# A change to a kernel

A Trainium2 kernel in Tile. Each change is traced through the code before it is run; then its result is given, and at the end why.

## The inputs

From the reference program:

~~~python
D_MODEL = 1024
BATCH = 1
SEQ = 512
DEPTH = 2
N_A = DEPTH // 2
N_B = DEPTH - N_A
PLE_DIM = 256
N_HEADS = 16
HEAD_DIM = 64
ROPE_DIM = 32
QK_DIM = HEAD_DIM + ROPE_DIM
Q_LORA = 384
KV_LORA = 256
MIX_WIDTH = N_HEADS * HEAD_DIM
MLA_IN = Q_LORA + KV_LORA + ROPE_DIM + MIX_WIDTH
SB_IN = 2 * MIX_WIDTH
ROPE_THETA = 10000.0
Q_BLOCK = 128
EPS = 1e-6
kernel_name = "yoco_mla_stickbreaking_hybrid"
_drawn_inputs = setup_inputs
def setup_inputs(seed: int = 0) -> dict:
    key = jax.random.key(seed)
    ks = jax.random.split(key, 24)
    def w(k, shape, fan_in):
        return jax.random.normal(k, shape, jnp.float32) * (fan_in ** -0.5)
    def gain(k, shape):
        return 1.0 + 0.02 * jax.random.normal(k, shape, jnp.float32)
    x = jax.random.normal(ks[0], (BATCH, SEQ, D_MODEL), jnp.float32)
    p = jax.random.normal(ks[1], (DEPTH, BATCH, SEQ, PLE_DIM), jnp.float32)
    offs = jax.random.randint(ks[2], (BATCH, 1), 0, 1024, dtype=jnp.int32)
    positions = offs + jnp.arange(SEQ, dtype=jnp.int32)[None, :]
    return {
        "x": x,
        "p": p,
        "positions": positions,
        "mla_ln_g": gain(ks[3], (N_A, D_MODEL)),
        "mla_w_in": w(ks[4], (N_A, D_MODEL, MLA_IN), D_MODEL),
        "mla_q_norm_g": gain(ks[5], (N_A, Q_LORA)),
        "mla_kv_norm_g": gain(ks[6], (N_A, KV_LORA)),
        "mla_w_q_up": w(ks[7], (N_A, Q_LORA, N_HEADS * QK_DIM), Q_LORA),
        "mla_w_kv_up": w(ks[8], (N_A, KV_LORA, N_HEADS * 2 * HEAD_DIM), KV_LORA),
        "mla_q_head_g": gain(ks[9], (N_A, QK_DIM)),
        "mla_k_head_g": gain(ks[10], (N_A, QK_DIM)),
        "mla_w_out": w(ks[11], (N_A, MIX_WIDTH, D_MODEL), MIX_WIDTH),
        "kv_ln_g": gain(ks[12], (D_MODEL,)),
        "w_kv_shared": w(ks[13], (D_MODEL, 2 * MIX_WIDTH), D_MODEL),
        "sb_ln_g": gain(ks[14], (N_B, D_MODEL)),
        "sb_w_in": w(ks[15], (N_B, D_MODEL, SB_IN), D_MODEL),
        "sb_w_out": w(ks[16], (N_B, MIX_WIDTH, D_MODEL), MIX_WIDTH),
        "ple_w_proj": w(ks[17], (DEPTH, PLE_DIM, D_MODEL), PLE_DIM),
        "ple_w_gate": w(ks[18], (DEPTH, D_MODEL, D_MODEL), D_MODEL),
    }
def setup_inputs(seed=0):
    import zlib
    import numpy as np
    out = dict(_drawn_inputs(seed))
    spreads = {}
    factors = {'mla_ln_g': 8.0,
     'mla_q_norm_g': 8.0,
     'mla_kv_norm_g': 8.0,
     'mla_q_head_g': 8.0,
     'mla_k_head_g': 8.0,
     'kv_ln_g': 8.0,
     'sb_ln_g': 8.0}
    for name, (base, spread) in spreads.items():
        noise = np.random.default_rng([zlib.crc32(name.encode()), seed]).standard_normal(out[name].shape)
        drawn = base * np.exp(spread * noise) if base else spread * noise
        out[name] = __import__('jax').numpy.asarray(drawn.astype(out[name].dtype))
    for name, factor in factors.items():
        out[name] = (out[name] * factor).astype(out[name].dtype)
    return out
~~~

## The kernel

This version passes the check below. Parts that the changes do not touch are left out, as marked.

~~~python
import concourse.bass as bass
from concourse import mybir
from concourse.masks import make_identity
F32 = mybir.dt.float32
F32R = mybir.dt.float32r
BF16 = mybir.dt.bfloat16
I32 = mybir.dt.int32
AF = mybir.ActivationFunctionType
ALU = mybir.AluOpType
AX = mybir.AxisListType
PSUM = bass.MemoryType.PSUM
DRAM = bass.MemoryType.DRAM
P = 128
S = 512
D = 1024
NK = D // P
NT = S // P
NH = 16
HD = 64
RD = 32
QK = HD + RD
QL = 384
KL = 256
GH = 4
NG = NH // GH
EPS = 1e-6
NEG = -1.0e30
NCOL = 29
C_LN, C_QN, C_KVN, C_KVLN, C_SBLN = 0, 8, 11, 13, 21
INV_FREQ = [1.0, 0.5623413324356079, 0.3162277638912201, 0.17782793939113617, 0.10000000149011612,
# ... lines 31 to 33 left out
PTC = 1664
def _two_pi_parts():
    import math
    rest = 2.0 * math.pi
    parts = []
    for _ in range(2):
        e = math.floor(math.log2(abs(rest)))
        q = 2.0 ** (e - 11)
        c = round(rest / q) * q
        parts.append(c)
        rest -= c
    parts.append(rest)
    return parts
def f32(ap):
    return ap.bitcast(F32)
def trunk_kernel(tc, A):
    from contextlib import ExitStack
    with ExitStack() as ctx:
        Trunk(ctx, tc, A).run()
class Trunk:
    def __init__(self, ctx, tc, A):
        self.tc, self.nc, self.A = tc, tc.nc, A
        self.cp = ctx.enter_context(tc.tile_pool(name="cp", bufs=1))
        self.sp = ctx.enter_context(tc.tile_pool(name="sp", bufs=1))
        self.pp = ctx.enter_context(tc.tile_pool(name="pp", bufs=1, space=PSUM))
        self.dp = ctx.enter_context(tc.tile_pool(name="dp", bufs=1, space=DRAM))
        self.n = 0
    BUFS = {"A": 8, "B": 10, "qk": 12, "gate": 8, "v": 2, "f": 7, "e": 4, "ws": 3, "wh": 2, "wl": 2, "R": 1,
            "sm": 16, "smg": 2, "g": 3, "s": 2, "t": 2, "o": 1}
    def t(self, shape, dt, tag):
        self.n += 1
        return self.sp.tile(shape, dt, tag=tag, name=f"{tag}{self.n}", bufs=self.BUFS[tag])
    def ps(self, shape, tag):
        self.n += 1
        return self.pp.tile(shape, F32, tag=tag, name=f"{tag}{self.n}", bufs=self.BUFS[tag])
    def const(self, shape, dt, name):
        return self.cp.tile(shape, dt, tag=name, name=name)
    def mm3(self, ps, wh, wl, xh, xl, first, last):
        mm = self.nc.tensor.matmul
        mm(ps, lhsT=wh, rhs=xl, start=first, stop=False)
        mm(ps, lhsT=wh, rhs=xh, start=False, stop=False)
        mm(ps, lhsT=wl, rhs=xh, start=False, stop=last)
    def split_w(self, src, shape, lo_engine=None):
        nc = self.nc
        wh = self.t(shape, F32R, "wh")
        wl = self.t(shape, F32R, "wl")
        nc.scalar.copy(out=wh, in_=src)
        (lo_engine or nc.gpsimd).tensor_tensor(out=wl, in0=src, in1=f32(wh), op=ALU.subtract)
        return wh, wl
    def load_w(self, src, shape):
        ws = self.t(shape, F32, "ws")
        self.nc.sync.dma_start(out=ws, in_=src)
        return ws
    def split_act(self, src, tag, scale=None, lo_engine=None):
        nc = self.nc
        if tag == "A":
            pair = self.t([P, 2, S], F32R, tag)
            hi, lo = pair[:, 0], pair[:, 1]
        else:
            hi, lo = [self.t([P, S], F32R, x) for x in ((tag, tag) if isinstance(tag, str) else tag)]
        if scale is None:
            nc.scalar.copy(out=hi, in_=src)
            (lo_engine or nc.vector).tensor_tensor(out=lo, in0=src, in1=f32(hi), op=ALU.subtract)
        else:
            nc.scalar.activation(hi, src, AF.Copy, scale=scale)
            nc.vector.scalar_tensor_tensor(out=lo, in0=src, scalar=scale, in1=f32(hi), op0=ALU.mult, op1=ALU.subtract)
        return hi, lo
    def gemm(self, w_dram, acts, evac, gain=None):
        for m in range(w_dram.shape[0]):
            self.gemm_chunk(w_dram[m], m, acts, evac, gain)
    def gemm_chunk(self, w_dram, m, acts, evac, gain=None):
        nc = self.nc
        nk = len(acts)
        ws = self.load_w(w_dram, [P, nk, P])
        lo_engine = None
        if gain is not None:
            nc.gpsimd.tensor_tensor(out=ws, in0=ws, in1=gain.unsqueeze(2).to_broadcast((P, nk, P)), op=ALU.mult)
            lo_engine = nc.vector
        wh, wl = self.split_w(ws, [P, nk, P], lo_engine)
        ps = self.ps([P, S], "g")
        for k in range(nk):
            xh, xl = acts[k]
            self.mm3(ps, wh[:, k], wl[:, k], xh, xl, k == 0, k == nk - 1)
        evac(m, ps)
    def row_of(self, col):
        nc = self.nc
        ps = self.ps([P, S], "o")
        for t in range(NT):
            nc.tensor.matmul(ps[:, t * P:(t + 1) * P], lhsT=col[:, t:t + 1].to_broadcast((P, P)), rhs=self.ident,
                             start=True, stop=True)
        r = self.t([P, S], F32, "R")
        nc.scalar.copy(out=r, in_=ps)
        return r
    def setup(self):
        nc, A = self.nc, self.A
        self.ident = self.const([P, P], F32, "ident")
        make_identity(nc, self.ident)
        self.identb = self.const([P, P], BF16, "identb")
        nc.vector.tensor_copy(out=self.identb, in_=self.ident)
        self.ones = self.const([P, P], F32, "ones")
        nc.vector.memset(self.ones, 1.0)
        self.mhalf = self.const([P, 1], F32, "mhalf")
        nc.vector.memset(self.mhalf, -0.5)
        self.mask = self.const([P, S], F32, "mask")
        nc.gpsimd.memset(self.mask, 0.0)
        nc.gpsimd.affine_select(out=self.mask[:, S - P:S], in_=self.mask[:, S - P:S], pattern=[[-1, P]],
                                compare_op=ALU.is_ge, fill=NEG, base=0, channel_multiplier=1)
        self.maskb = self.const([P, P], BF16, "maskb")
        nc.gpsimd.memset(self.maskb, 0.0)
        nc.gpsimd.affine_select(out=self.maskb, in_=self.maskb, pattern=[[-1, P]],
                                compare_op=ALU.is_ge, fill=NEG, base=-1, channel_multiplier=1)
        self.pt = []
        for i in range(2):
            pair = []
            for nm in "hl":
                t = self.const([P, PTC], F32R, f"pt{nm}{i}")
                nc.vector.memset(f32(t[:, 3 * 384 + 256:3 * 384 + 384]), 0.0)
                pair.append(t)
            self.pt.append(pair)
    def load_small(self):
        nc, A = self.nc, self.A
        self.hg = self.const([QK, 2], F32, "hg")
        nc.sync.dma_start(out=self.hg, in_=A["head_cols"])
        self.grow = self.const([P, 2 * RD], F32, "grow")
        nc.sync.dma_start(out=self.grow, in_=A["rope_gains"].to_broadcast((P, 2 * RD)))
        self.pos = self.const([P, NT], I32, "pos")
        nc.sync.dma_start(out=self.pos, in_=A["positions"])
    def rope_tables(self):
        nc = self.nc
        v = nc.vector
        H = RD // 2
        shp = [P, NT, H]
        inv = self.const([P, H], F32, "inv")
        for i, f in enumerate(INV_FREQ):
            nc.gpsimd.memset(inv[:, i:i + 1], f)
        posf = self.const([P, NT], F32, "posf")
        v.tensor_copy(out=posf, in_=self.pos)
        r = self.const(shp, F32, "ang")
        v.tensor_tensor(out=r, in0=posf.unsqueeze(2).to_broadcast(shp), in1=inv.unsqueeze(1).to_broadcast(shp),
                        op=ALU.mult)
        magic = 1.5 * 2.0 ** 23
        k = self.const(shp, F32, "turn")
        kh = self.const(shp, F32, "turnh")
        v.tensor_scalar(out=k, in0=r, scalar1=0.15915494309189535, scalar2=magic, op0=ALU.mult, op1=ALU.add)
        v.tensor_scalar(out=k, in0=k, scalar1=-magic, scalar2=None, op0=ALU.add)
        v.tensor_scalar(out=kh, in0=k, scalar1=1.0 / 2048, scalar2=magic, op0=ALU.mult, op1=ALU.add)
        v.tensor_scalar(out=kh, in0=kh, scalar1=-magic, scalar2=2048.0, op0=ALU.add, op1=ALU.mult)
        v.tensor_tensor(out=k, in0=k, in1=kh, op=ALU.subtract)
        for c in _two_pi_parts():
            for q in (kh, k):
                v.scalar_tensor_tensor(out=r, in0=q, scalar=-c, in1=r, op0=ALU.mult, op1=ALU.add)
        lim = 3.1415925
        v.tensor_scalar(out=r, in0=r, scalar1=lim, scalar2=-lim, op0=ALU.min, op1=ALU.max)
        cos, sin = k, kh
        nc.scalar.activation(sin, r, AF.Sin)
        v.scalar_tensor_tensor(out=r, in0=r, scalar=-1.0, in1=r, op0=ALU.mult, op1=ALU.max)
        v.tensor_scalar(out=r, in0=r, scalar1=-1.0, scalar2=1.5707963267948966, op0=ALU.mult, op1=ALU.add)
        nc.scalar.activation(cos, r, AF.Sin)
        self.tabs = []
        for i in range(2):
            ct = self.const([P, NT, RD], F32, f"ct{i}")
            st = self.const([P, NT, RD], F32, f"st{i}")
            g1 = self.grow[:, i * RD:i * RD + H].unsqueeze(1).to_broadcast(shp)
            g2 = self.grow[:, i * RD + H:(i + 1) * RD].unsqueeze(1).to_broadcast(shp)
            v.tensor_tensor(out=ct[:, :, 0:H], in0=cos, in1=g1, op=ALU.mult)
            v.tensor_tensor(out=ct[:, :, H:RD], in0=cos, in1=g2, op=ALU.mult)
            v.scalar_tensor_tensor(out=st[:, :, 0:H], in0=sin, scalar=-1.0, in1=g2, op0=ALU.mult, op1=ALU.mult)
            v.tensor_tensor(out=st[:, :, H:RD], in0=sin, in1=g1, op=ALU.mult)
            self.tabs.append((ct, st))
    def rope(self, out, x, ct, st):
        nc = self.nc
        H = RD // 2
        t1 = self.t(list(x.shape), F32, "f")
        if len(x.shape) == 4:
            ct, st = [a.unsqueeze(2).to_broadcast(x.shape) for a in (ct, st)]
        lo, hi = [(slice(None),) * (len(x.shape) - 1) + (q,) for q in (slice(0, H), slice(H, RD))]
        nc.gpsimd.tensor_tensor(out=t1[lo], in0=x[hi], in1=st[lo], op=ALU.mult)
        nc.gpsimd.tensor_tensor(out=t1[hi], in0=x[lo], in1=st[hi], op=ALU.mult)
        nc.gpsimd.tensor_tensor(out=out, in0=x, in1=ct, op=ALU.mult)
        nc.gpsimd.tensor_tensor(out=out, in0=out, in1=t1, op=ALU.add)
    def mla_in(self):
        nc, A = self.nc, self.A
        gc = self.const([P, NCOL], F32, "gc")
        self.gc = gc
        nc.sync.dma_start(out=gc, in_=A["gain_cols"])
        MC = (QL + KL) // P
        acc = [self.ps([P, S], "g") for _ in range(3)] + [self.ps([P, S], "s") for _ in range(2)]
        xacts = []
        sqx = self.t([P, S], F32, "f")
        for k in range(NK):
            xs = self.t([P, S], F32, "f")
            nc.sync.dma_start(out=xs, in_=A["xT"][k])
            ws = self.load_w(A["w_c"][k], [P, QL + KL])
            if k == 0:
                wr = self.const([P, NK, RD], F32, "wr")
                wrh = self.const([P, NK, RD], F32R, "wrh")
                wrl = self.const([P, NK, RD], F32R, "wrl")
            xh, xl = self.split_act(xs, "A", scale=gc[:, C_LN + k:C_LN + k + 1])
            xacts.append((xh, xl))
            wh, wl = self.split_w(ws, [P, QL + KL])
            for m in range(MC):
                self.mm3(acc[m], wh[:, m * P:(m + 1) * P], wl[:, m * P:(m + 1) * P], xh, xl, k == 0, k == NK - 1)
            if k == 0:
                nc.scalar.activation(sqx, xs, AF.Square)
            else:
                sq = self.t([P, S], F32, "f")
                nc.scalar.activation(sq, xs, AF.Square)
                nc.gpsimd.tensor_tensor(out=sqx, in0=sqx, in1=sq, op=ALU.add)
        self.xacts = xacts
        nc.sync.dma_start(out=wr, in_=A["w_r"])
        self.load_small()
        sqs = []
        lats = []
        for m in range(MC):
            lats.append(self.split_act(acc[m], "B", scale=gc[:, C_QN + m:C_QN + m + 1]))
            if m in (0, QL // P):
                sq = self.t([P, S], F32, "f")
                nc.scalar.activation(sq, acc[m], AF.Square)
                sqs.append(sq)
            else:
                s2 = self.t([P, S], F32, "f")
                nc.scalar.activation(s2, acc[m], AF.Square)
# ... lines 256 to 266 left out
        vx, vq, vkv, exx, euq, t0, skv2, krc = [w[:, i] for i in range(8)]
        v.tensor_scalar(out=vx, in0=st[:, 0], scalar1=1.0 / D, scalar2=EPS, op0=ALU.mult, op1=ALU.add)
        v.tensor_scalar(out=exx, in0=vx, scalar1=EPS, scalar2=None, op0=ALU.mult)
        v.scalar_tensor_tensor(out=vq, in0=st[:, 1], scalar=1.0 / QL, in1=exx, op0=ALU.mult, op1=ALU.add)
        v.scalar_tensor_tensor(out=vkv, in0=st[:, 2], scalar=1.0 / KL, in1=exx, op0=ALU.mult, op1=ALU.add)
        v.tensor_scalar(out=euq, in0=vq, scalar1=EPS, scalar2=None, op0=ALU.mult)
        self.euq = euq
        sx = self.const([P, 2, NT], F32, "sxkv")
        nc.gpsimd.tensor_tensor(out=sx[:, 0], in0=vx, in1=self.mhalf.to_broadcast((P, NT)), op=ALU.pow)
        nc.gpsimd.tensor_tensor(out=sx[:, 1], in0=vkv, in1=self.mhalf.to_broadcast((P, NT)), op=ALU.pow)
        self.sx, self.skv = sx[:, 0], sx[:, 1]
        v.scalar_tensor_tensor(out=skv2, in0=self.skv, scalar=1.0 / QK, in1=self.skv, op0=ALU.mult, op1=ALU.mult)
        self.skv2 = skv2
        self.R1 = self.row_of(self.sx)
        self.krw = (wr, wrh, wrl, t0, krc)
        hs = self.const([QK, 1], F32, "hs")
        nc.vector.memset(hs, QK ** -0.5)
        nc.vector.scalar_tensor_tensor(out=hs[0:HD], in0=self.hg[0:HD, 0:1], scalar=QK ** -0.5,
                                       in1=self.hg[0:HD, 1:2], op0=ALU.mult, op1=ALU.mult)
        self.hs = hs
    def k_rope(self):
        nc, v = self.nc, self.nc.vector
        wr, wrh, wrl, t0, krc = self.krw
        nc.scalar.copy(out=wrh, in_=wr)
        v.tensor_tensor(out=wrl, in0=wr, in1=f32(wrh), op=ALU.subtract)
        kt = self.ps([RD, S], "t")
        for k in range(NK):
            xh, xl = self.xacts[k]
            self.mm3(kt, wrh[:, k], wrl[:, k], xh, xl, k == 0, k == NK - 1)
        krt = self.t([RD, S], F32, "f")
        nc.scalar.copy(out=krt, in_=kt)
        kps = self.ps([P, NT, RD], "t")
        for t in range(NT):
            nc.tensor.transpose(kps[:, t], krt[:, t * P:(t + 1) * P], self.ident[0:RD, 0:RD])
        kr = self.const([P, NT, RD], F32, "kr")
        v.tensor_copy(out=kr, in_=kps)
        ksq = self.t([P, NT, RD], F32, "f")
        v.tensor_tensor(out=ksq, in0=kr, in1=kr, op=ALU.mult)
        v.tensor_reduce(t0, ksq, axis=AX.X, op=ALU.add)
        v.tensor_tensor(out=krc, in0=self.sx, in1=self.sx, op=ALU.mult)
        v.scalar_tensor_tensor(out=krc, in0=krc, scalar=1.0 / QK, in1=t0, op0=ALU.mult, op1=ALU.mult)
        v.tensor_scalar(out=krc, in0=krc, scalar1=EPS, scalar2=None, op0=ALU.add)
        self.krc = krc
        self.rope_tables()
        self.krot = self.const([P, NT, RD], F32, "krot")
        self.rope(self.krot, kr, *self.tabs[1])
    def gate_evac(self, R):
        nc = self.nc
        def evac(m, ps):
            g = self.t([P, S], F32, "gate")
            nc.vector.tensor_tensor(out=g, in0=ps, in1=R, op=ALU.mult)
            sg = self.t([P, S], F32, "f")
            nc.scalar.activation(sg, g, AF.Sigmoid)
            nc.gpsimd.tensor_tensor(out=g, in0=g, in1=sg, op=ALU.mult)
            self.gates[m] = g
        return evac
    def mla_group(self, g, res):
        nc, A, v = self.nc, self.A, self.nc.vector
        wq = self.load_w(A["w_q"][g], [P, 3, GH * QK])
        wqh, wql = self.split_w(wq, [P, 3, GH * QK])
        qn = [self.t([P, 2, GH, QK], F32, "A") for _ in range(2)]
        sm = self.t([P, 8, NT * GH], F32, "smg")
        ssq, uq, rq, ssk, uk, rk, fa, fb = [sm[:, i] for i in range(8)]
        for t in range(NT):
            ts = slice(t * P, (t + 1) * P)
            ps = self.ps([P, GH * QK], "g")
            for k in range(3):
                ch, cl = self.cq[k]
                self.mm3(ps, ch[:, ts], cl[:, ts], wqh[:, k], wql[:, k], k == 0, k == 2)
            sq = self.t([P, GH, QK], F32, "f")
            nc.scalar.activation(sq, ps, AF.Square)
            nc.scalar.copy(out=qn[t // 2][:, t % 2], in_=ps)
            v.tensor_reduce(ssq[:, t * GH:(t + 1) * GH], sq, axis=AX.X, op=ALU.add)
            if t == 1:
                yield
        b4 = lambda a: a.unsqueeze(2).to_broadcast((P, NT, GH))
        r4 = lambda a: a.rearrange("p (t h) -> p t h", t=NT)
        v.scalar_tensor_tensor(out=r4(uq), in0=r4(ssq), scalar=1.0 / QK, in1=b4(self.euq), op0=ALU.mult, op1=ALU.add)
        nc.gpsimd.tensor_tensor(out=rq, in0=uq, in1=self.mhalf.to_broadcast((P, NT * GH)), op=ALU.pow)
        for i, q in enumerate(qn):
            qa = q.rearrange("p t h d -> p (t h) d")
            n = 2 * GH
            v.tensor_tensor(out=qa, in0=qa, in1=rq[:, i * n:(i + 1) * n].unsqueeze(2).to_broadcast((P, n, QK)),
                            op=ALU.mult)
            self.rope(q[:, :, :, HD:QK], q[:, :, :, HD:QK], *[x[:, 2 * i:2 * i + 2] for x in self.tabs[0]])
        yield
        wk = self.load_w(A["w_kv"][g], [P, 2, 2 * GH * HD])
        wkh, wkl = self.split_w(wk, [P, 2, 2 * GH * HD])
        kn = [self.t([P, 2, GH, QK], F32, "A") for _ in range(2)]
        V = self.t([P, NT, GH, 2 * HD], F32R, "v")
        for t in range(NT):
            ts = slice(t * P, (t + 1) * P)
            ps = self.ps([P, 2, GH, HD], "g")
            for k in range(2):
                ch, cl = self.ckv[k]
                self.mm3(ps, ch[:, ts], cl[:, ts], wkh[:, k], wkl[:, k], k == 0, k == 1)
            sq = self.t([P, GH, HD], F32, "f")
            nc.scalar.activation(sq, ps[:, 0], AF.Square)
            nc.scalar.copy(out=kn[t // 2][:, t % 2, :, 0:HD], in_=ps[:, 0])
            v.tensor_reduce(ssk[:, t * GH:(t + 1) * GH], sq, axis=AX.X, op=ALU.add)
            self.v_evac(V[:, t], ps[:, 1], self.skv[:, t:t + 1])
            if t == 1:
                yield
        v.tensor_tensor(out=r4(uk), in0=r4(ssk), in1=b4(self.skv2), op=ALU.mult)
        v.tensor_tensor(out=r4(uk), in0=r4(uk), in1=b4(self.krc), op=ALU.add)
        nc.gpsimd.tensor_tensor(out=rk, in0=uk, in1=self.mhalf.to_broadcast((P, NT * GH)), op=ALU.pow)
        v.tensor_tensor(out=r4(fa), in0=r4(rk), in1=b4(self.skv), op=ALU.mult)
        v.tensor_tensor(out=r4(fb), in0=r4(rk), in1=b4(self.sx), op=ALU.mult)
        for i, k in enumerate(kn):
            ka = k.rearrange("p t h d -> p (t h) d")
            n = 2 * GH
            v.tensor_tensor(out=ka[:, :, 0:HD], in0=ka[:, :, 0:HD],
                            in1=fa[:, i * n:(i + 1) * n].unsqueeze(2).to_broadcast((P, n, HD)), op=ALU.mult)
            v.tensor_tensor(out=k[:, :, :, HD:QK],
                            in0=self.krot[:, 2 * i:2 * i + 2].unsqueeze(2).to_broadcast((P, 2, GH, RD)),
                            in1=r4(fb)[:, 2 * i:2 * i + 2].unsqueeze(3).to_broadcast((P, 2, GH, RD)), op=ALU.mult)
        res[:] = [qn, kn, V]
    def v_evac(self, V, ps, scale):
        nc = self.nc
        hi, lo, src = V[:, :, 0:HD], V[:, :, HD:2 * HD], ps
        nc.scalar.activation(hi, src, AF.Copy, scale=scale)
        nc.vector.scalar_tensor_tensor(out=lo, in0=src, scalar=scale, in1=f32(hi), op0=ALU.mult, op1=ALU.subtract)
    def head_t(self, src, hh, scale):
        nc = self.nc
        ps = self.ps([QK, S], "t")
        for t in range(NT):
            nc.tensor.transpose(ps[:, t * P:(t + 1) * P], src[t // 2][:, t % 2, hh], self.ident)
        hi = self.t([QK, S], F32R, "qk")
        lo = self.t([QK, S], F32R, "qk")
        if scale is None:
            nc.scalar.copy(out=hi, in_=ps)
            nc.vector.tensor_tensor(out=lo, in0=ps, in1=f32(hi), op=ALU.subtract)
        else:
            nc.scalar.activation(hi, ps, AF.Copy, scale=scale)
            nc.vector.scalar_tensor_tensor(out=lo, in0=ps, scalar=scale, in1=f32(hi), op0=ALU.mult, op1=ALU.subtract)
        return hi, lo
    def pt_evac(self, h, j, e):
        nc = self.nc
        pt = self.pt[h % 2]
        ps = self.ps([P, j + 1, P], "t")
        for c in range(j + 1):
            nc.tensor.transpose(ps[:, c], e[:, c * P:(c + 1) * P], self.ident)
        views = [bass.AP(x.tensor, x[:, j * P:(j + 1) * P].offset, [list(x.ap[0]), [384, j + 1], [1, P]]) for x in pt]
        nc.scalar.copy(out=views[0], in_=ps)
        nc.vector.tensor_tensor(out=views[1], in0=ps, in1=f32(views[0]), op=ALU.subtract)
    def av(self, h, V):
        nc = self.nc
        pt = self.pt[h % 2]
        hh = h % GH
        ps = self.ps([P, S], "o")
        for c in range(NT):
            q0 = min(c, NT - 2) * P
            for i, x in enumerate(pt):
                nc.tensor.matmul(ps[:, q0:S], lhsT=V[:, c, hh], rhs=x[:, c * 384 + q0:c * 384 + S],
                                 start=(c == 0 and i == 0), stop=(c == NT - 1 and i == 1))
        main, rest = (slice(0, HD), slice(HD, P)) if h % 2 == 0 else (slice(HD, P), slice(0, HD))
        if h % 2 == 0:
            self.opair = self.t([P, S], F32, "f")
        tmp = self.opair
        nc.scalar.copy(out=tmp[main], in_=ps[rest])
        nc.vector.tensor_tensor(out=tmp[main], in0=ps[main], in1=tmp[main], op=ALU.add)
        if h % 2 == 1:
            g = self.gates[h // 2]
            nc.gpsimd.tensor_tensor(out=g, in0=g, in1=tmp, op=ALU.mult)
    def mla_prep(self, h, qn, kn, V):
        hh = h % GH
        return self.head_t(qn, hh, self.hs) + self.head_t(kn, hh, None) + (V,)
    def mla_front(self, j, qh, ql, kh, kl, V):
        nc, v = self.nc, self.nc.vector
        n = (j + 1) * P
        nn = max(n, 2 * P)
        js = slice(j * P, n)
        ps = self.ps([P, S], "s")
        self.mm3(ps[:, 0:nn], qh[:, js], ql[:, js], kh[:, 0:nn], kl[:, 0:nn], True, True)
        e = self.t([P, S], F32, "e")
        st = self.t([P, 4], F32, "sm")
# ... lines 443 to 450 left out
    def sb_group(self, g, res):
        nc, A, v = self.nc, self.A, self.nc.vector
        ks, qs = {}, {}
        def k_evac(m, ps):
            kr = self.t([P, S], F32, "f")
            v.tensor_tensor(out=kr, in0=ps, in1=self.R2, op=ALU.mult)
            a = self.t([P, S], F32R, "B")
            b = self.t([P, S], F32R, "B")
            lo, hi = slice(0, HD), slice(HD, P)
            nc.scalar.copy(out=a[lo], in_=kr[lo])
            nc.scalar.copy(out=b[hi], in_=kr[hi])
            v.tensor_tensor(out=a[hi], in0=kr[lo], in1=f32(a[lo]), op=ALU.subtract)
            v.tensor_tensor(out=b[lo], in0=kr[hi], in1=f32(b[hi]), op=ALU.subtract)
            ks[2 * m], ks[2 * m + 1] = a, b
        def q_evac(m, ps):
            qr = self.t([P, S], F32, "f")
            v.tensor_tensor(out=qr, in0=ps, in1=self.R2, op=ALU.mult)
            for i, own in enumerate((slice(0, HD), slice(HD, P))):
                oth = slice(HD, P) if i == 0 else slice(0, HD)
                a = self.t([P, S], F32R, "qk")
                b = self.t([P, S], F32R, "qk")
                nc.scalar.copy(out=a[own], in_=qr[own])
                nc.scalar.copy(out=a[oth], in_=qr[own])
                v.tensor_tensor(out=b[own], in0=qr[own], in1=f32(a[own]), op=ALU.subtract)
                v.tensor_tensor(out=b[oth], in0=qr[own], in1=f32(a[own]), op=ALU.subtract)
                qs[2 * m + i] = (a, b)
        gkv = self.gc[:, C_KVLN:C_KVLN + NK]
        gsb = self.gc[:, C_SBLN:C_SBLN + NK]
        for m in (2 * g, 2 * g + 1):
            self.gemm_chunk(A["w_k"][m], m, self.x2, k_evac, gkv)
            yield
        for m in (2 * g, 2 * g + 1):
            self.gemm_chunk(A["w_sq"][m], m, self.x2, q_evac, gsb)
            yield
        V = self.t([P, NT, GH, 2 * HD], F32R, "v")
        halves = []
        for i in range(2):
            src = self.load_w(A["w_v"][g, i], [P, NK // 2, GH * HD])
            gk = self.gc[:, C_KVLN + i * 4:C_KVLN + i * 4 + 4].unsqueeze(2).to_broadcast((P, 4, GH * HD))
            nc.gpsimd.tensor_tensor(out=src, in0=src, in1=gk, op=ALU.mult)
            halves.append(self.split_w(src, [P, 4, GH * HD], nc.vector))
        for t in range(NT):
            ts = slice(t * P, (t + 1) * P)
            ps = self.ps([P, GH, HD], "g")
            for k in range(NK):
                xh, xl = self.x2[k]
                wh, wl = halves[k // 4]
                self.mm3(ps, xh[:, ts], xl[:, ts], wh[:, k % 4], wl[:, k % 4], k == 0, k == NK - 1)
            self.v_evac(V[:, t], ps, self.r2[:, t:t + 1])
            if t == 1:
                yield
        for m in (2 * g, 2 * g + 1):
            yield
            self.gemm_chunk(A["w_sg"][m], m, self.x2, self.gate_evac(self.R2), gsb)
        res[:] = [qs, ks, V]
    def sb_prep(self, h, qs, ks, V):
        return qs[h] + (ks[h], V)
    def sb_front(self, j, qa, qb, k, V):
        nc, v = self.nc, self.nc.vector
        n = (j + 1) * P
        nn = max(n, 2 * P)
        js = slice(j * P, n)
        ps = self.ps([P, S], "s")
        nc.tensor.matmul(ps[:, 0:nn], lhsT=qa[:, js], rhs=k[:, 0:nn], start=True, stop=False)
        nc.tensor.matmul(ps[:, 0:nn], lhsT=qb[:, js], rhs=k[:, 0:nn], start=False, stop=False)
        nc.tensor.matmul(ps[:, js], lhsT=self.identb, rhs=self.maskb, start=False, stop=True)
        om = self.t([P, S + 8], F32, "e")
# ... lines 518 to 524 left out
        return b
    def pp_gemm(self, i):
        nc, A = self.nc, self.A
        pacts = []
        for k in range(2):
            ps = self.t([P, S], F32, "f")
            nc.sync.dma_start(out=ps, in_=A["pT"][i, k])
            pacts.append(self.split_act(ps, "B"))
        self.ppt = [None] * NK
        big = self.t([P, NK // 2, S], F32, "v")
        for half in range(2):
            wh, wl = self.split_w(self.load_w(A["w_pp"][i, half], [P, 4, 2, P]), [P, 4, 2, P])
            for mc in range(4):
                ps = self.ps([P, S], "g")
                for k in range(2):
                    xh, xl = pacts[k]
                    self.mm3(ps, wh[:, mc, k], wl[:, mc, k], xh, xl, k == 0, k == 1)
                o = self.t([P, S], F32, "B") if half == 0 else big[:, mc]
                nc.scalar.copy(out=o, in_=ps)
                self.ppt[half * 4 + mc] = o
    def out_ple(self, i, w_out, resid, w_gate, finish):
        nc, A, v = self.nc, self.A, self.nc.vector
        x1 = [None] * NK
        def evac(m, ps):
            xs = self.t([P, S], F32, "f")
            nc.sync.dma_start(out=xs, in_=resid[m])
            v.tensor_tensor(out=xs, in0=ps, in1=xs, op=ALU.add)
            x1[m] = self.split_act(xs, "qk" if m < 6 else "B")
        self.gemm(w_out, self.og, evac)
        def evac2(m, ps):
            g = self.t([P, S], F32, "f")
            nc.scalar.activation(g, ps, AF.Sigmoid)
            nc.gpsimd.tensor_tensor(out=g, in0=g, in1=self.ppt[m], op=ALU.mult)
            v.tensor_tensor(out=g, in0=g, in1=f32(x1[m][0]), op=ALU.add)
            v.tensor_tensor(out=g, in0=g, in1=f32(x1[m][1]), op=ALU.add)
            finish(m, g)
        self.gemm(w_gate, x1, evac2)
    def layer(self, group, units, prep, front, prep_lead, lead, av_lag):
        grps, heads, es = {}, {}, {}
        NS = NH * NT
        GS = GH * NT
        gens = []
        for g in range(NG):
            grps[g] = []
            gens.append(group(g, grps[g]))
        for _ in gens[0]:
            pass
        done = [0] * NG
        for i in range(-prep_lead, NS + lead + av_lag):
            ip = i + prep_lead
            if ip < NS:
                g = ip // GS + 1
                if g < NG:
                    while done[g] * GS < units * (ip % GS + 1):
                        next(gens[g], None)
                        done[g] += 1
                if ip % NT == 0:
                    if ip % GS == 0:
                        for _ in gens[ip // GS]:
                            pass
                    heads[ip // NT] = prep(ip // NT, *grps[ip // GS])
            if 0 <= i < NS:
                es[i] = front(i % NT, *heads[i // NT])
            b = i - lead
            if 0 <= b < NS:
                self.pt_evac(b // NT, b % NT, es.pop(b))
            c = b - av_lag
            if 0 <= c < NS and c % NT == NT - 1:
                self.av(c // NT, heads[c // NT][-1])
        for i in range(NK):
            self.og[i] = self.split_act(self.gates[i], "A")
    def run(self):
        nc, A, v = self.nc, self.A, self.nc.vector
        self.setup()
        self.mla_in()
        self.gates = [None] * NK
        self.og = [None] * NK
        for m in range(NK):
            self.gemm_chunk(A["w_g"][m], m, self.xacts, self.gate_evac(self.R1))
            if m == 1:
                self.k_rope()
        self.layer(self.mla_group, 4, self.mla_prep, self.mla_front, 3, 2, 1)
        self.pp_gemm(0)
        x2d = self.dp.tile([NK, P, S], F32, tag="x2d", name="x2d")
        self.x2 = [None] * NK
        sqx = self.t([P, S], F32, "f")
        def fin0(m, x):
            nc.sync.dma_start(out=x2d[m], in_=x)
            self.x2[m] = self.split_act(x, "A")
            if m == 0:
                nc.scalar.activation(sqx, x, AF.Square)
            else:
                sq = self.t([P, S], F32, "f")
                nc.scalar.activation(sq, x, AF.Square)
                nc.gpsimd.tensor_tensor(out=sqx, in0=sqx, in1=sq, op=ALU.add)
        self.out_ple(0, A["w_o"][0], A["xT"], A["w_pg"][0], fin0)
        sps = self.ps([P, NT], "o")
        for t in range(NT):
            nc.tensor.matmul(sps[:, t:t + 1], lhsT=sqx[:, t * P:(t + 1) * P], rhs=self.ones[:, 0:1],
                             start=True, stop=True)
        r2 = self.const([P, NT], F32, "r2")
        v.tensor_scalar(out=r2, in0=sps, scalar1=1.0 / D, scalar2=EPS, op0=ALU.mult, op1=ALU.add)
        nc.gpsimd.tensor_tensor(out=r2, in0=r2, in1=self.mhalf.to_broadcast((P, NT)), op=ALU.pow)
        self.r2 = r2
        self.R2 = self.row_of(r2)
        self.gates = [None] * NK
        self.og = [None] * NK
        self.layer(self.sb_group, 8, self.sb_prep, self.sb_front, 2, 1, 1)
        self.pp_gemm(1)
        def fin1(m, x):
            nc.sync.dma_start(out=A["out"][m], in_=x)
        self.out_ple(1, A["w_o"][1], x2d, A["w_pg"][1], fin1)
def pack(inp):
# ... lines 638 to 640 left out
    def wst(w):
        k, m = w.shape
        return c(w.reshape(k // P, P, m // P, P).transpose(2, 1, 0, 3))
    def cols(g):
        return g.reshape(-1, P).T
# ... lines 646 to 668 left out
def kernel(**inputs):
# ... lines 670 to 675 left out
    A = {}
    for n, a in arrays.items():
        A[n] = nc.dram_tensor(f"in_{n}", a.shape, mybir.dt.from_np(a.dtype), kind="ExternalInput").ap()
    A["out"] = nc.dram_tensor("out", [NK, P, S], F32, kind="ExternalOutput").ap()
# ... lines 680 to 685 left out
~~~

## The check

Each version is built for the chip and then run in the instruction-level simulator with its race detector on. The run must end, and the outputs must be finite and agree with the reference within bounds. A version can fail by a data race, a semaphore race, a deadlock, NaN or inf, wrong values, a read of memory that it has not written, or a refusal by the build. The simulator fills memory that was never written with NaN and refuses most reads of bytes that still belong to an earlier tile. Tile gives a tile its slot at its first write; tiles of one tag take their slots in the order in which the code first writes them, while other ready work may be reordered; a deadlock over slots is found when the kernel is built.

## Change 1, to the kernel above

~~~diff
--- before.py
+++ after.py
@@ -58,7 +58,7 @@
         self.pp = ctx.enter_context(tc.tile_pool(name="pp", bufs=1, space=PSUM))
         self.dp = ctx.enter_context(tc.tile_pool(name="dp", bufs=1, space=DRAM))
         self.n = 0
-    BUFS = {"A": 8, "B": 10, "qk": 12, "gate": 8, "v": 2, "f": 7, "e": 4, "ws": 3, "wh": 2, "wl": 2, "R": 1,
+    BUFS = {"A": 8, "B": 10, "qk": 8, "hat": 6, "gate": 8, "v": 2, "f": 6, "e": 4, "ws": 3, "wh": 2, "wl": 2, "R": 1,
             "sm": 16, "smg": 2, "g": 3, "s": 2, "t": 2, "o": 1}
     def t(self, shape, dt, tag):
         self.n += 1
@@ -75,10 +75,11 @@
         mm(ps, lhsT=wl, rhs=xh, start=False, stop=last)
     def split_w(self, src, shape, lo_engine=None):
         nc = self.nc
+        lo_engine = lo_engine or self.lo_engine
         wh = self.t(shape, F32R, "wh")
         wl = self.t(shape, F32R, "wl")
         nc.scalar.copy(out=wh, in_=src)
-        (lo_engine or nc.gpsimd).tensor_tensor(out=wl, in0=src, in1=f32(wh), op=ALU.subtract)
+        lo_engine.tensor_tensor(out=wl, in0=src, in1=f32(wh), op=ALU.subtract)
         return wh, wl
     def load_w(self, src, shape):
         ws = self.t(shape, F32, "ws")
@@ -134,7 +135,7 @@
         nc.vector.memset(self.ones, 1.0)
         self.mhalf = self.const([P, 1], F32, "mhalf")
         nc.vector.memset(self.mhalf, -0.5)
-        self.mask = self.const([P, S], F32, "mask")
+        self.mask = self.const([P, S], BF16, "mask")
         nc.gpsimd.memset(self.mask, 0.0)
         nc.gpsimd.affine_select(out=self.mask[:, S - P:S], in_=self.mask[:, S - P:S], pattern=[[-1, P]],
                                 compare_op=ALU.is_ge, fill=NEG, base=0, channel_multiplier=1)
@@ -224,10 +225,6 @@
             xs = self.t([P, S], F32, "f")
             nc.sync.dma_start(out=xs, in_=A["xT"][k])
             ws = self.load_w(A["w_c"][k], [P, QL + KL])
-            if k == 0:
-                wr = self.const([P, NK, RD], F32, "wr")
-                wrh = self.const([P, NK, RD], F32R, "wrh")
-                wrl = self.const([P, NK, RD], F32R, "wrl")
             xh, xl = self.split_act(xs, "A", scale=gc[:, C_LN + k:C_LN + k + 1])
             xacts.append((xh, xl))
             wh, wl = self.split_w(ws, [P, QL + KL])
@@ -240,7 +237,6 @@
                 nc.scalar.activation(sq, xs, AF.Square)
                 nc.gpsimd.tensor_tensor(out=sqx, in0=sqx, in1=sq, op=ALU.add)
         self.xacts = xacts
-        nc.sync.dma_start(out=wr, in_=A["w_r"])
         self.load_small()
         sqs = []
         lats = []
@@ -278,7 +274,7 @@
         v.scalar_tensor_tensor(out=skv2, in0=self.skv, scalar=1.0 / QK, in1=self.skv, op0=ALU.mult, op1=ALU.mult)
         self.skv2 = skv2
         self.R1 = self.row_of(self.sx)
-        self.krw = (wr, wrh, wrl, t0, krc)
+        self.krw = (t0, krc)
         hs = self.const([QK, 1], F32, "hs")
         nc.vector.memset(hs, QK ** -0.5)
         nc.vector.scalar_tensor_tensor(out=hs[0:HD], in0=self.hg[0:HD, 0:1], scalar=QK ** -0.5,
@@ -286,9 +282,8 @@
         self.hs = hs
     def k_rope(self):
         nc, v = self.nc, self.nc.vector
-        wr, wrh, wrl, t0, krc = self.krw
-        nc.scalar.copy(out=wrh, in_=wr)
-        v.tensor_tensor(out=wrl, in0=wr, in1=f32(wrh), op=ALU.subtract)
+        t0, krc = self.krw
+        wrh, wrl = self.split_w(self.load_w(self.A["w_r"], [P, NK, RD]), [P, NK, RD])
         kt = self.ps([RD, S], "t")
         for k in range(NK):
             xh, xl = self.xacts[k]
@@ -310,21 +305,26 @@
         self.rope_tables()
         self.krot = self.const([P, NT, RD], F32, "krot")
         self.rope(self.krot, kr, *self.tabs[1])
-    def gate_evac(self, R):
-        nc = self.nc
+    def gate_raw(self, R, tag):
         def evac(m, ps):
-            g = self.t([P, S], F32, "gate")
-            nc.vector.tensor_tensor(out=g, in0=ps, in1=R, op=ALU.mult)
-            sg = self.t([P, S], F32, "f")
-            nc.scalar.activation(sg, g, AF.Sigmoid)
-            nc.gpsimd.tensor_tensor(out=g, in0=g, in1=sg, op=ALU.mult)
+            g = self.t([P, S], F32, tag)
+            self.nc.vector.tensor_tensor(out=g, in0=ps, in1=R, op=ALU.mult)
             self.gates[m] = g
         return evac
+    def silu(self, m):
+        nc = self.nc
+        sg = self.t([P, S], F32, "f")
+        nc.scalar.activation(sg, self.gates[m], AF.Sigmoid)
+        nc.gpsimd.tensor_tensor(out=self.gates[m], in0=self.gates[m], in1=sg, op=ALU.mult)
+    def gated(self, m):
+        o = self.outs[m]
+        self.nc.gpsimd.tensor_tensor(out=o, in0=o, in1=self.gates[m], op=ALU.mult)
+        self.og[m] = self.split_act(o, "A")
     def mla_group(self, g, res):
         nc, A, v = self.nc, self.A, self.nc.vector
         wq = self.load_w(A["w_q"][g], [P, 3, GH * QK])
         wqh, wql = self.split_w(wq, [P, 3, GH * QK])
-        qn = [self.t([P, 2, GH, QK], F32, "A") for _ in range(2)]
+        qn = [self.t([P, NT, 2, QK], F32, "hat") for _ in range(2)]
         sm = self.t([P, 8, NT * GH], F32, "smg")
         ssq, uq, rq, ssk, uk, rk, fa, fb = [sm[:, i] for i in range(8)]
         for t in range(NT):
@@ -335,7 +335,8 @@
                 self.mm3(ps, ch[:, ts], cl[:, ts], wqh[:, k], wql[:, k], k == 0, k == 2)
             sq = self.t([P, GH, QK], F32, "f")
             nc.scalar.activation(sq, ps, AF.Square)
-            nc.scalar.copy(out=qn[t // 2][:, t % 2], in_=ps)
+            for i in range(2):
+                nc.scalar.copy(out=qn[i][:, t].rearrange("p h d -> p (h d)"), in_=ps[:, 2 * i * QK:2 * (i + 1) * QK])
             v.tensor_reduce(ssq[:, t * GH:(t + 1) * GH], sq, axis=AX.X, op=ALU.add)
             if t == 1:
                 yield
@@ -344,15 +345,13 @@
         v.scalar_tensor_tensor(out=r4(uq), in0=r4(ssq), scalar=1.0 / QK, in1=b4(self.euq), op0=ALU.mult, op1=ALU.add)
         nc.gpsimd.tensor_tensor(out=rq, in0=uq, in1=self.mhalf.to_broadcast((P, NT * GH)), op=ALU.pow)
         for i, q in enumerate(qn):
-            qa = q.rearrange("p t h d -> p (t h) d")
-            n = 2 * GH
-            v.tensor_tensor(out=qa, in0=qa, in1=rq[:, i * n:(i + 1) * n].unsqueeze(2).to_broadcast((P, n, QK)),
+            v.tensor_tensor(out=q, in0=q, in1=r4(rq)[:, :, 2 * i:2 * i + 2].unsqueeze(3).to_broadcast((P, NT, 2, QK)),
                             op=ALU.mult)
-            self.rope(q[:, :, :, HD:QK], q[:, :, :, HD:QK], *[x[:, 2 * i:2 * i + 2] for x in self.tabs[0]])
+            self.rope(q[:, :, :, HD:QK], q[:, :, :, HD:QK], *self.tabs[0])
         yield
         wk = self.load_w(A["w_kv"][g], [P, 2, 2 * GH * HD])
         wkh, wkl = self.split_w(wk, [P, 2, 2 * GH * HD])
-        kn = [self.t([P, 2, GH, QK], F32, "A") for _ in range(2)]
+        kn = [self.t([P, NT, 2, QK], F32, "hat") for _ in range(2)]
         V = self.t([P, NT, GH, 2 * HD], F32R, "v")
         for t in range(NT):
             ts = slice(t * P, (t + 1) * P)
@@ -362,7 +361,8 @@
                 self.mm3(ps, ch[:, ts], cl[:, ts], wkh[:, k], wkl[:, k], k == 0, k == 1)
             sq = self.t([P, GH, HD], F32, "f")
             nc.scalar.activation(sq, ps[:, 0], AF.Square)
-            nc.scalar.copy(out=kn[t // 2][:, t % 2, :, 0:HD], in_=ps[:, 0])
+            for i in range(2):
+                nc.scalar.copy(out=kn[i][:, t, :, 0:HD], in_=ps[:, 0, 2 * i:2 * i + 2])
             v.tensor_reduce(ssk[:, t * GH:(t + 1) * GH], sq, axis=AX.X, op=ALU.add)
             self.v_evac(V[:, t], ps[:, 1], self.skv[:, t:t + 1])
             if t == 1:
@@ -373,13 +373,11 @@
         v.tensor_tensor(out=r4(fa), in0=r4(rk), in1=b4(self.skv), op=ALU.mult)
         v.tensor_tensor(out=r4(fb), in0=r4(rk), in1=b4(self.sx), op=ALU.mult)
         for i, k in enumerate(kn):
-            ka = k.rearrange("p t h d -> p (t h) d")
-            n = 2 * GH
-            v.tensor_tensor(out=ka[:, :, 0:HD], in0=ka[:, :, 0:HD],
-                            in1=fa[:, i * n:(i + 1) * n].unsqueeze(2).to_broadcast((P, n, HD)), op=ALU.mult)
-            v.tensor_tensor(out=k[:, :, :, HD:QK],
-                            in0=self.krot[:, 2 * i:2 * i + 2].unsqueeze(2).to_broadcast((P, 2, GH, RD)),
-                            in1=r4(fb)[:, 2 * i:2 * i + 2].unsqueeze(3).to_broadcast((P, 2, GH, RD)), op=ALU.mult)
+            hs = slice(2 * i, 2 * i + 2)
+            v.tensor_tensor(out=k[:, :, :, 0:HD], in0=k[:, :, :, 0:HD],
+                            in1=r4(fa)[:, :, hs].unsqueeze(3).to_broadcast((P, NT, 2, HD)), op=ALU.mult)
+            v.tensor_tensor(out=k[:, :, :, HD:QK], in0=self.krot.unsqueeze(2).to_broadcast((P, NT, 2, RD)),
+                            in1=r4(fb)[:, :, hs].unsqueeze(3).to_broadcast((P, NT, 2, RD)), op=ALU.mult)
         res[:] = [qn, kn, V]
     def v_evac(self, V, ps, scale):
         nc = self.nc
@@ -390,7 +388,7 @@
         nc = self.nc
         ps = self.ps([QK, S], "t")
         for t in range(NT):
-            nc.tensor.transpose(ps[:, t * P:(t + 1) * P], src[t // 2][:, t % 2, hh], self.ident)
+            nc.tensor.transpose(ps[:, t * P:(t + 1) * P], src[hh // 2][:, t, hh % 2], self.ident)
         hi = self.t([QK, S], F32R, "qk")
         lo = self.t([QK, S], F32R, "qk")
         if scale is None:
@@ -421,13 +419,10 @@
                                  start=(c == 0 and i == 0), stop=(c == NT - 1 and i == 1))
         main, rest = (slice(0, HD), slice(HD, P)) if h % 2 == 0 else (slice(HD, P), slice(0, HD))
         if h % 2 == 0:
-            self.opair = self.t([P, S], F32, "f")
-        tmp = self.opair
+            self.outs[h // 2] = self.t([P, S], F32, self.out_tag)
+        tmp = self.outs[h // 2]
         nc.scalar.copy(out=tmp[main], in_=ps[rest])
         nc.vector.tensor_tensor(out=tmp[main], in0=ps[main], in1=tmp[main], op=ALU.add)
-        if h % 2 == 1:
-            g = self.gates[h // 2]
-            nc.gpsimd.tensor_tensor(out=g, in0=g, in1=tmp, op=ALU.mult)
     def mla_prep(self, h, qn, kn, V):
         hh = h % GH
         return self.head_t(qn, hh, self.hs) + self.head_t(kn, hh, None) + (V,)
@@ -468,7 +463,7 @@
             for i, own in enumerate((slice(0, HD), slice(HD, P))):
                 oth = slice(HD, P) if i == 0 else slice(0, HD)
                 a = self.t([P, S], F32R, "qk")
-                b = self.t([P, S], F32R, "qk")
+                b = self.t([P, S], F32R, "hat")
                 nc.scalar.copy(out=a[own], in_=qr[own])
                 nc.scalar.copy(out=a[oth], in_=qr[own])
                 v.tensor_tensor(out=b[own], in0=qr[own], in1=f32(a[own]), op=ALU.subtract)
@@ -499,9 +494,6 @@
             self.v_evac(V[:, t], ps, self.r2[:, t:t + 1])
             if t == 1:
                 yield
-        for m in (2 * g, 2 * g + 1):
-            yield
-            self.gemm_chunk(A["w_sg"][m], m, self.x2, self.gate_evac(self.R2), gsb)
         res[:] = [qs, ks, V]
     def sb_prep(self, h, qs, ks, V):
         return qs[h] + (ks[h], V)
@@ -542,6 +534,8 @@
                 o = self.t([P, S], F32, "B") if half == 0 else big[:, mc]
                 nc.scalar.copy(out=o, in_=ps)
                 self.ppt[half * 4 + mc] = o
+                if mc % 2:
+                    yield
     def out_ple(self, i, w_out, resid, w_gate, finish):
         nc, A, v = self.nc, self.A, self.nc.vector
         x1 = [None] * NK
@@ -549,7 +543,8 @@
             xs = self.t([P, S], F32, "f")
             nc.sync.dma_start(out=xs, in_=resid[m])
             v.tensor_tensor(out=xs, in0=ps, in1=xs, op=ALU.add)
-            x1[m] = self.split_act(xs, "qk" if m < 6 else "B")
+            x1[m] = self.split_act(xs, ("qk", "gate"))
+        self.lo_engine = v
         self.gemm(w_out, self.og, evac)
         def evac2(m, ps):
             g = self.t([P, S], F32, "f")
@@ -559,30 +554,24 @@
             v.tensor_tensor(out=g, in0=g, in1=f32(x1[m][1]), op=ALU.add)
             finish(m, g)
         self.gemm(w_gate, x1, evac2)
-    def layer(self, group, units, prep, front, prep_lead, lead, av_lag):
-        grps, heads, es = {}, {}, {}
+    def layer(self, windows, prep, front, pair, prep_lead, lead, av_lag):
+        heads, es = {}, {}
         NS = NH * NT
         GS = GH * NT
-        gens = []
-        for g in range(NG):
-            grps[g] = []
-            gens.append(group(g, grps[g]))
-        for _ in gens[0]:
-            pass
         done = [0] * NG
         for i in range(-prep_lead, NS + lead + av_lag):
             ip = i + prep_lead
             if ip < NS:
-                g = ip // GS + 1
-                if g < NG:
-                    while done[g] * GS < units * (ip % GS + 1):
-                        next(gens[g], None)
-                        done[g] += 1
+                g = ip // GS
                 if ip % NT == 0:
-                    if ip % GS == 0:
-                        for _ in gens[ip // GS]:
-                            pass
-                    heads[ip // NT] = prep(ip // NT, *grps[ip // GS])
+                    heads[ip // NT] = prep(ip // NT, *self.groups[g])
+                n, gen = windows[g]
+                while done[g] * GS < n * (ip % GS + 1):
+                    next(gen, None)
+                    done[g] += 1
+                if ip % GS == GS - 1:
+                    for _ in gen:
+                        pass
             if 0 <= i < NS:
                 es[i] = front(i % NT, *heads[i // NT])
             b = i - lead
@@ -590,21 +579,43 @@
                 self.pt_evac(b // NT, b % NT, es.pop(b))
             c = b - av_lag
             if 0 <= c < NS and c % NT == NT - 1:
-                self.av(c // NT, heads[c // NT][-1])
-        for i in range(NK):
-            self.og[i] = self.split_act(self.gates[i], "A")
+                h = c // NT
+                self.av(h, heads[h][-1])
+                if h % 2:
+                    pair(h // 2)
+    def chain(self, *parts):
+        for p in parts:
+            if callable(p):
+                p()
+                yield
+            else:
+                yield from p
     def run(self):
         nc, A, v = self.nc, self.A, self.nc.vector
+        self.lo_engine = nc.gpsimd
         self.setup()
         self.mla_in()
-        self.gates = [None] * NK
-        self.og = [None] * NK
-        for m in range(NK):
-            self.gemm_chunk(A["w_g"][m], m, self.xacts, self.gate_evac(self.R1))
-            if m == 1:
-                self.k_rope()
-        self.layer(self.mla_group, 4, self.mla_prep, self.mla_front, 3, 2, 1)
-        self.pp_gemm(0)
+        self.gates, self.outs, self.og = [[None] * NK for _ in range(3)]
+        self.groups = [[] for _ in range(NG)]
+        self.out_tag = "f"
+        def gate1(m, act):
+            self.gemm_chunk(A["w_g"][m], m, self.xacts, self.gate_raw(self.R1, "gate"))
+            if act:
+                self.silu(m)
+        def silus():
+            for m in range(4, NK):
+                self.silu(m)
+        grp = lambda g: self.mla_group(g, self.groups[g])
+        self.k_rope()
+        for _ in grp(0):
+            pass
+        for m in range(4):
+            gate1(m, True)
+        windows = [(6, self.chain(grp(1), lambda: gate1(4, False), lambda: gate1(5, False))),
+                   (7, self.chain(grp(2), lambda: gate1(6, False), lambda: gate1(7, False), silus)),
+                   (4, self.chain(grp(3))),
+                   (4, self.pp_gemm(0))]
+        self.layer(windows, self.mla_prep, self.mla_front, self.gated, 3, 2, 1)
         x2d = self.dp.tile([NK, P, S], F32, tag="x2d", name="x2d")
         self.x2 = [None] * NK
         sqx = self.t([P, S], F32, "f")
@@ -627,10 +638,28 @@
         nc.gpsimd.tensor_tensor(out=r2, in0=r2, in1=self.mhalf.to_broadcast((P, NT)), op=ALU.pow)
         self.r2 = r2
         self.R2 = self.row_of(r2)
-        self.gates = [None] * NK
-        self.og = [None] * NK
-        self.layer(self.sb_group, 8, self.sb_prep, self.sb_front, 2, 1, 1)
-        self.pp_gemm(1)
+        self.gates, self.outs, self.og = [[None] * NK for _ in range(3)]
+        self.groups = [[] for _ in range(NG)]
+        self.out_tag = "gate"
+        gsb = self.gc[:, C_SBLN:C_SBLN + NK]
+        def gate2(m):
+            def f():
+                self.gemm_chunk(A["w_sg"][m], m, self.x2, self.gate_raw(self.R2, "f"), gsb)
+                self.silu(m)
+                if self.outs[m] is not None:
+                    self.gated(m)
+            return f
+        def pair2(m):
+            if self.gates[m] is not None:
+                self.gated(m)
+        grp = lambda g: self.sb_group(g, self.groups[g])
+        for _ in grp(0):
+            pass
+        windows = [(6, grp(1)),
+                   (7, self.chain(grp(2), gate2(0))),
+                   (8, self.chain(grp(3), gate2(1), gate2(2))),
+                   (9, self.chain(*[gate2(m) for m in range(3, NK)], self.pp_gemm(1)))]
+        self.layer(windows, self.sb_prep, self.sb_front, pair2, 2, 1, 1)
         def fin1(m, x):
             nc.sync.dma_start(out=A["out"][m], in_=x)
         self.out_ple(1, A["w_o"][1], x2d, A["w_pg"][1], fin1)
~~~

### Trace

1. Hunks in diff order.
 - `BUFS`: qk 12→8, new hat 6, f 7→6.
 - `split_w`: lo engine defaults to `self.lo_engine`.
 - `mask`: F32→BF16.
 - `mla_in`, `k_rope`: `wr` constants become ws/wh/wl tiles.
 - `gate_raw`, `silu`, `gated` replace `gate_evac`; `gated` also writes `og` in tag A.
 - `mla_group`, `head_t`: qn/kn become [P,NT,2,QK] in tag hat, split by head pair.
 - `av`: output goes to `self.outs[h // 2]`, and the gate multiply is gone.
 - `sb_group`: `b` moves to hat; the gate chunks leave.
 - `pp_gemm` becomes a generator.
 - `out_ple`: x1 in qk/gate, lo_engine becomes vector.
 - `layer`: windows and a `pair` callback; `chain` added.
 - `run`: gates and pp_gemm placed in windows.

2. Does SBUF still fit? Bytes per partition: A 32768, B 20480, qk 16384, hat 6×3072=18432, gate 16384, v 16384, f 12288, e 8320, ws 3×4608=13824, wh+wl 18432, R 2048, sm 512 (padded), smg 1024: 177280. The visible constants (four pt of 6656, mask 1024, tables, small ones) come to about 33824. The sum is about 211104, against about 208 KiB after the DMA scratch that the Trainium skill subtracts on its SBUF page. It fits on the visible lines; hidden tiles are not countable.

3. Are new names bound before use? `self.lo_engine = nc.gpsimd` precedes `setup`; `outs`, `groups` and `out_tag` precede the first group. `krw` shrinks on both sides. `w_r` goes through `load_w` with [P,8,32], smaller than the slot maximum. No read precedes its assignment here.

4. Are qn/kn indices consistent? Copy i takes `ps[:, 2*i*QK:2*(i+1)*QK]`, heads 2i and 2i+1, and `head_t` reads `src[hh // 2][:, t, hh % 2]`. The factors `r4(rq)[:, :, 2*i:2*i+2]` use the same t-major layout that `ssq[:, t*GH:(t+1)*GH]` writes. Rope now takes the full tables with NT=4, and its t1 is 4·2·32 floats, inside an f slot. For kn, columns 0:HD come from the copies and HD:QK from krot·fb, so all 96 are written.

5. Does the BF16 mask suit its reader? That lies in the omitted lines of `mla_front`, so it is undecided.

6. Can tag hat (6) stall? Group g holds 4; the next group's qn takes 2, and its kn needs 2 more. `prep(4g+1)` frees qn[0] and kn[0]. In window 1 (n=7) the third call comes when 32 < 7x, x=5, ip%16=4, and prep is coded earlier in that iteration. The slots come from earlier code.

7. Can tag A deadlock in the first layer? xacts fill all 8 slots until gate1(7), yet `gated(0)` writes og[0] at ip=13. gate1(7) is coded at ip=25 (64 < 7x, x=10). Until then outs[0] and outs[1] hold two of the six f slots, and gate1 needs only ws, wh, wl, g and gate slots, with 8 gate slots for 8 gates. The work that frees A never sits behind an A tile, so og can wait without a cycle.

8. Tags B and v around `pp_gemm(0)`: cq/ckv hold 10 B tiles until group 3 is built in window 2; pacts 4 and o 4 then fit. `big` takes V2's slot after head 11. In the second layer, o tiles wait for earlier k tiles freed by fronts; those fronts need no g tile by then. No cycle appears. x1 uses 8 qk and 8 gate slots, freed by the heads and gated outputs.

9. Layer 2 call times: `layer(..., pair2, 2, 1, 1)` gives ip=i+2, b=i-1, c=i-2, so c=ip-4. `av(h)` runs when c=4h+3, at ip=4h+7. Hence av(2m) runs at ip=8m+7 and av(2m+1) at ip=8m+11. Within an iteration the window calls come before `front`, `pt_evac` and `av`.

10. Can `if self.outs[m] is not None` be true while the pair is half done? `av` assigns `self.outs[h // 2]` at even h and writes only `tmp[0:64]`; the odd head writes 64:128. The danger is gate2(m) at ip 8m+8 to 8m+11, the last included because the window goes first.
 - gate2(0): window 1, sixth call, 80 < 7x, x=12, ip=27; danger 8–11. Clear.
 - gate2(1): window 2, sixth call, 80 < 8x, x=11, ip=42; danger 16–19. Clear.
 - gate2(2): 96 < 8x, x=13, ip=44; danger 24–27. Clear.
 - gate2(3): window 3 (n=9), 0 < 9, ip=48; danger 32–35. Clear.
 - gate2(4): 16 < 9x, x=2, ip=49; danger 40–43. Clear.
 - gate2(5): 32 < 9x; 27 fails at x=3, 36 passes at x=4, so ip=51; danger 48–51. This one hits.

11. Following gate2(5). At ip=47, c=43 and av(10) binds outs[5], a fresh tile of tag gate, and writes partitions 0:64. At ip=51 the window runs gate2(5): `gemm_chunk`, `silu(5)`, then `outs[5]` is not None, so `gated(5)` issues `tensor_tensor(out=o, in0=o, in1=self.gates[m], op=ALU.mult)` over all 128 partitions. av(11), at c=47, is coded later in the same iteration. In code order, partitions 64:128 of this tile have no writer before that read. Tile tracks dependencies in traced order, so no reordering puts av(11)'s write first.

12. What lies in those bytes? The gate slot last held a lo half of x1 from `out_ple(0)`, written on all 128 partitions. The new tile's upper half still belongs to that earlier tile, and such a read is refused. Were it allowed, pair2(5) at ip=51 would find gates[5] set and gate the pair a second time, giving wrong values as well.

13. Remaining gates: gate2(6) at 48 < 9x, x=6, ip=53, before av(12) at ip=55, so outs[6] is None and pair2 gates it. gate2(7) at 64 < 9x, x=8, ip=55, before av(14) at ip=63. Both fine; only m=5 falls in the gap.

14. Weighing. Space is tight but visibly fits, and the slot chains close. The half-written outs[5] follows from static loop arithmetic and occurs on every schedule. Wrong values would come only after that read. The forecast is a refused read of bytes of an earlier tile.

Verdict before the run: it reads memory that it has not written, or goes out of bounds (chance of passing: 4 in 100).

### Result

The version read memory that it had not written, or went out of bounds.

~~~text
RuntimeError: Attempt to read data for sbuf tensor gate1164_5921 (id: 811) accessed memory that's potentially conflicting with
  - gate699_3306 (line 65, 
~~~

## Trying a fix

Step 11 found this fault: `gate1164_5921` matches the half-written `outs[5]`, and `gate699_3306` the earlier tile still owning its upper bytes. The message is cut after `line 65, `. The repair can supply a mark of a finished pair; `pair2` alone runs exactly then.

~~~diff
--- before.py
+++ after.py
@@ -643,12 +643,14 @@
         self.out_tag = "gate"
         gsb = self.gc[:, C_SBLN:C_SBLN + NK]
+        ready = set()
         def gate2(m):
             def f():
                 self.gemm_chunk(A["w_sg"][m], m, self.x2, self.gate_raw(self.R2, "f"), gsb)
                 self.silu(m)
-                if self.outs[m] is not None:
+                if m in ready:
                     self.gated(m)
             return f
         def pair2(m):
+            ready.add(m)
             if self.gates[m] is not None:
                 self.gated(m)
~~~

At ip=51 `gate2(5)` finds 5 absent from `ready` and only prepares the gate; `av(11)` then fills partitions 64:128 and `pair2(5)` gates the pair once. Pairs 0 to 4 are gated by `gate2`, pairs 5 to 7 by `pair2`. This gives eight `og` pairs in tag A instead of nine. No tile is added and the slot chains stay short. The remaining risk is a wrong value or a race that the first error hid, which weighs little. Chance of passing: 90 in 100.

The patched version passed the check.

The run confirms that gating pair 5 only after both heads have written is enough to pass; the patched version was not run on a chip. It cures the fault, since `gated(5)` now runs once, on a whole tile. It adds no wait beyond the data's own order and gives up no part of the change. By the call times, no other pair needs mending. The call times and the count of eight against nine are arithmetic that no run printed.

## Why change 1 failed

The deciding rule is the check's stated one: most reads of bytes that still belong to an earlier tile are refused. A Python test such as `is not None` shows that the tile is bound, which the even head already does, and says nothing of the odd head's half. In the older kernel the multiply stood under `if h % 2 == 1` in `av`, after both halves were written.

A chip would be harmed (not run): by the code, `pair2(5)` gates partitions 0:64 a second time.

The trace in hindsight. The forecast was right. Steps 9 to 11 decided it, and they hold. The recounts of the other gates (ip 27, 42, 44, 48, 49, 53, 55) hold too, so m=5 alone is hit. Step 5 rests on the left-out lines of `mla_front`, and step 2 on a total that hidden tiles could alter; the failing run reached the simulator, so the space sum did not refuse the build, and the patched version passed with the BF16 mask. The double gating in step 12 was not seen in a run of its own; `ready` removes it as well. Step 6 counts tag hat for the first layer only. In the second layer the fourth call of window 0 (48 < 6x, x=9, ip=8) asks for the slot of head 1's `b`, whose last front is coded at ip=9, so there the slot comes from later code; the patched version passed with it.

To carry over. When work moves into interleaved windows and a Python-side test such as `is not None` decides whether a tile is complete, check for each index whether the test can run between the partial writes, computing both iteration numbers, or let the test read a mark that is set only after the last partial write, as `ready` is.
